# A change to a kernel

A Trainium2 kernel in Tile. Each change is traced through the code before it is run; then its result is given, and at the end why.

## The inputs

From the reference program:

~~~python
D_MODEL = 1024
BATCH = 1
SEQ = 1024
DEPTH = 1
DEC_BATCH = 1
DEC_SEQ = 256
PAST_LEN = 128
DN_HEADS = 4
DN_DK = 128
DN_DV = 128
DN_QK = DN_HEADS * DN_DK
DN_V = DN_HEADS * DN_DV
DN_CHUNK = 64
CONV_K = 5
DN_CONV_CH = 2 * DN_QK + DN_V
SG_GROUPS = 4
SG_GROUP_DIM = 128
SG_WIDTH = SG_GROUPS * SG_GROUP_DIM
SG_CHUNK = 128
N_MEM = 256
XA_HEADS = 4
XA_HEAD_DIM = D_MODEL // XA_HEADS
D_FF = ((8 * D_MODEL + 3 * 256 - 1) // (3 * 256)) * 256
N_IN = DN_CONV_CH + 4 * DN_HEADS + DN_V + 2 * SG_WIDTH + 2 * D_MODEL
EPS = 1e-6
kernel_name = 'hybrid_deltanet_gmlp_memxattn_encoder'
_drawn_inputs = setup_inputs
def setup_inputs(seed: int = 0) -> dict:
    key = jax.random.key(seed)
    ks = iter(jax.random.split(key, 48))
    f32 = jnp.float32
    nrm = lambda shape, fan: jax.random.normal(next(ks), shape, f32) * (fan ** -0.5)
    gain = lambda shape: 1.0 + 0.02 * jax.random.normal(next(ks), shape, f32)
    small = lambda shape: 0.02 * jax.random.normal(next(ks), shape, f32)
    nl = DEPTH
    a_log = jnp.log(jax.random.uniform(next(ks), (nl, 2, DN_HEADS), f32, 1.0, 16.0))
    dt = jnp.exp(jax.random.uniform(next(ks), (nl, 2, DN_HEADS), f32, np.log(1e-3), np.log(1e-1)))
    dt_bias = dt + jnp.log(-jnp.expm1(-dt))
    return {
        'x_prompt': jax.random.normal(next(ks), (BATCH, SEQ, D_MODEL), f32),
        'x_sample': jax.random.normal(next(ks), (DEC_BATCH, DEC_SEQ, D_MODEL), f32),
        'mem_prompt': jax.random.normal(next(ks), (BATCH, N_MEM, D_MODEL), f32),
        'mem_sample': jax.random.normal(next(ks), (DEC_BATCH, N_MEM, D_MODEL), f32),
        'norm_mix_w': gain((nl, D_MODEL)),
        'w_in': nrm((nl, D_MODEL, N_IN), D_MODEL),
        'conv_w': nrm((nl, CONV_K, DN_CONV_CH), CONV_K),
        'dn_a_log': a_log,
        'dn_dt_bias': dt_bias,
        'dn_norm_w': gain((nl, DN_DV)),
        'w_up_a': nrm((nl, DN_V, D_MODEL), DN_V),
        'sg_ln_w': gain((nl, SG_WIDTH)),
        'sg_ln_b': small((nl, SG_WIDTH)),
        'sg_w': nrm((nl, SG_GROUPS, SG_CHUNK, SG_CHUNK), SG_CHUNK),
        'sg_b': small((nl, SG_GROUPS, SG_CHUNK)),
        'w_up_b': nrm((nl, SG_WIDTH, D_MODEL), SG_WIDTH),
        'w_out': nrm((nl, D_MODEL, D_MODEL), D_MODEL),
        'norm_xa_w': gain((nl, D_MODEL)),
        'norm_mem_w': gain((nl, D_MODEL)),
        'xa_w_q': nrm((nl, D_MODEL, D_MODEL), D_MODEL),
        'xa_w_kv': nrm((nl, D_MODEL, 2 * D_MODEL), D_MODEL),
        'xa_w_o': nrm((nl, D_MODEL, D_MODEL), D_MODEL),
        'norm_ffn_w': gain((nl, D_MODEL)),
        'ffn_w_gate_up': nrm((nl, D_MODEL, 2 * D_FF), D_MODEL),
        'ffn_w_down': nrm((nl, D_FF, D_MODEL), D_FF),
        'final_norm_w': gain((D_MODEL,)),
    }
def setup_inputs(seed=0):
    import zlib
    import numpy as np
    out = dict(_drawn_inputs(seed))
    spreads = {}
    factors = {'norm_mix_w': 3.59,
     'dn_norm_w': 7.843,
     'sg_ln_w': 7.599,
     'sg_ln_b': 8.0,
     'sg_b': 8.0,
     'norm_xa_w': 8.0,
     'norm_mem_w': 8.0,
     'norm_ffn_w': 15.284,
     'final_norm_w': 7.883}
    for name, (base, spread) in spreads.items():
        noise = np.random.default_rng([zlib.crc32(name.encode()), seed]).standard_normal(out[name].shape)
        drawn = base * np.exp(spread * noise) if base else spread * noise
        out[name] = __import__('jax').numpy.asarray(drawn.astype(out[name].dtype))
    for name, factor in factors.items():
        out[name] = (out[name] * factor).astype(out[name].dtype)
    return out
~~~

## The kernel

This version passes the check below. Parts that the changes do not touch are left out, as marked.

~~~python
import math
from contextlib import ExitStack
import concourse.bass as bass
import concourse.tile as tile
from concourse import mybir
from concourse._compat import with_exitstack
F32 = mybir.dt.float32
F32R = mybir.dt.float32r
I32 = mybir.dt.int32
AF = mybir.ActivationFunctionType
ALU = mybir.AluOpType
AX = mybir.AxisListType
PSUM = bass.MemoryType.PSUM
DRAM = bass.MemoryType.DRAM
P = 128
D = 1024
KT = D // P
NP, NS = 1024, 256
NTOK = NP + NS
NCH = NTOK // P
# ... lines 21 to 24 left out
BLOCKS = ((0, 512), (512, 512), (1024, 256))
# ... lines 26 to 30 left out
S_MIX, S_XA, S_MEM, S_FFN, S_FIN, S_CONV, S_DNW, S_LNW, S_LNB = 0, 8, 16, 24, 32, 40, 100, 101, 105
# ... lines 32 to 36 left out
class Side:
    def __init__(self, gen, at):
        self.gen, self.at = gen, at
class Trunk:
    def __init__(self, ctx, tc, a):
        self.ctx, self.tc, self.a = ctx, tc, a
        self.nc = tc.nc
        self.clock = 0.0
        self.sides = []
        self.order, self.taken, self.split_done, self.loaded = [], 0, 0, 0
        self.raws, self.tiles = {}, {}
        self.pending = {}
        self.lo_vector = False
    def pump(self):
        for s in list(self.sides):
            while s.at <= self.clock:
# ... lines 53 to 58 left out
    def main(self, gen):
        for _ in gen:
            self.pump()
    def side(self, gen):
        s = Side(gen, self.clock)
        self.sides.append(s)
        return s
    def finish(self, *which):
        while any(s in self.sides for s in which):
            self.clock = max(self.clock, min(s.at for s in self.sides))
            self.pump()
    def until(self, s, ready):
        while not ready():
# ... lines 72 to 82 left out
    def mm3(self, ps, pairs, start=True, stop=True, more=False):
        last = len(pairs) - 1
        for i, (wh, wl, xh, xl) in enumerate(pairs):
            self.mm(ps, wh, xh, start and i == 0, False, more)
            self.mm(ps, wh, xl, False, False, more)
            self.mm(ps, wl, xh, False, stop and i == last, more)
            yield 0
    def tr(self, out, x, ident):
        self.clock += 64
        self.nc.tensor.transpose(out, x, ident)
    def split(self, hi, lo, src, eng=None):
        self.nc.scalar.activation(hi, src, AF.Copy)
        (eng or self.nc.vector).tensor_tensor(out=lo, in0=src, in1=f32(hi), op=ALU.subtract)
# ... lines 96 to 109 stand in the diff
            p = getattr(self, key)
            hi = p.tile([P, 1024], F32R, tag="whi", name="whi")
            lo = p.tile([P, 1024], F32R, tag="wlo", name="wlo")
            self.split(hi, lo, self.raws.pop(j), self.nc.vector if self.lo_vector else self.nc.gpsimd)
            self.tiles[j] = (hi, lo)
            self.split_done += 1
    def take(self):
        i = self.taken
        self.taken += 1
        self.split_w(i)
        self.load(i + 1)
        return self.tiles.pop(i)
    def ahead(self):
        self.split_w(self.taken)
        self.load(self.taken + 1)
@with_exitstack
def trunk_kernel(ctx: ExitStack, tc: tile.TileContext, a):
    nc = tc.nc
    V, S, G, T, SY = nc.vector, nc.scalar, nc.gpsimd, nc.tensor, nc.sync
    K = Trunk(ctx, tc, a)
    mm, mm3, tr, split = K.mm, K.mm3, K.tr, K.split
    def pool(name, bufs=1, **kw):
        if kw.get("space") != DRAM:
            kw["reuse_waits"] = "tile"
        return tc.tile_pool(name=name, bufs=bufs, **kw)
    cp = ctx.enter_context(pool("const"))
    wp = K.wp = ctx.enter_context(pool("w", 2))
    hp = ctx.enter_context(pool("h"))
    pm = ctx.enter_context(pool("pm", 4, space=PSUM))
    pq = ctx.enter_context(pool("pq", 4, space=PSUM))
    dp = ctx.enter_context(pool("dram", space=DRAM))
    ctx.enter_context(tc.manual_schedule(engines={nc.tensor.engine}))
# ... lines 142 to 144 left out
    for h in range(HEADS):
        for kind in range(3):
            plan.append(("conv", kind, h))
            plan += [("gate", i) for i in fills[n : n + FILL[h][kind]]]
            n += FILL[h][kind]
    plan += [("gate", i) for i in fills[n:]]
    order = [(a["w_u"][g], "wp") for g in range(4)]
    for job in plan:
        if job[0] == "conv":
            order.append((a["w_qkv"][job[1] * 4 + job[2]], "wp"))
        elif job[0] == "gate":
            order.append((a["w_g"][job[1]], "wp"))
    order += [(a["w_k"][m], "wp") for m in range(KT)]
# ... lines 158 to 167 stand in the diff
    tri = [cst[:, C_TRI + d * P : C_TRI + (d + 1) * P] for d in range(2)]
    neg = [cst[:, C_NEG + d * P : C_NEG + (d + 1) * P] for d in range(2)]
    m64, m128 = cst[:, C_M64 : C_M64 + P], cst[:, C_M128 : C_M128 + P]
    bdm = cst[:, C_BD : C_BD + 4]
    one = cst[:, C_ONE : C_ONE + 1]
    def bank(p=pq, tag="b"):
        return p.tile([P, 512], F32, tag=tag, name="bank")
    def wk(w, k, m=P):
        return w[0][:, k * m : (k + 1) * m], w[1][:, k * m : (k + 1) * m]
    def rsqrt(y, x, scratch):
        V.tensor_scalar(out=y.bitcast(I32), in0=x.bitcast(I32), scalar1=-0.5, scalar2=float(0x5F3759DF), op0=ALU.mult, op1=ALU.add)
        for _ in range(3):
            V.scalar_tensor_tensor(out=scratch, in0=y, scalar=-0.5, in1=x, op0=ALU.mult, op1=ALU.mult)
            V.tensor_tensor(out=scratch, in0=scratch, in1=y, op=ALU.mult)
            V.scalar_tensor_tensor(out=y, in0=scratch, scalar=1.5, in1=y, op0=ALU.add, op1=ALU.mult)
    class Norm:
        def __init__(self, p, n):
            self.p, self.n = p, n
            self.acc = p.tile([P, 512], F32, tag="nacc", name="nacc", bufs=2)[:, :n]
            self.k = 0
            self.apart = None
        def add(self, x, eng=None, apart=False):
            if apart:
                self.apart = self.p.tile([P, 512], F32, tag="nsq", name="nsq", bufs=3)[:, : self.n]
                S.activation(self.apart, x, AF.Square)
            elif self.k == 0:
                S.activation(self.acc, x, AF.Square)
            else:
                sq = self.p.tile([P, 512], F32, tag="nsq", name="nsq", bufs=3)[:, : self.n]
                S.activation(sq, x, AF.Square)
                (eng or V).tensor_tensor(out=self.acc, in0=self.acc, in1=sq, op=ALU.add)
            self.k += 1
        def rest(self, xk, wcol, sink, pace=1300, shared=(), lag=1500, ks=range(KT), inplace=False, ready=None, halves=1, lag2=2800):
            p, n = self.p, self.n
            nb = n // P
            yield lag
            pc = bank()
            parts = [self.acc[:, i * n : (i + 1) * n] for i in range(halves)]
            if self.apart is not None:
                parts.append(self.apart)
            for c in range(nb):
                for t in parts:
                    mm(pc[:, c : c + 1], t[:, c * P : (c + 1) * P], one, t is parts[0], t is parts[-1])
            y = p.tile([P, 4], F32, tag="nst", name="nst", bufs=2)[:, :nb]
            ms, sc = pc[:, 4 : 4 + nb], pc[:, 8 : 8 + nb]
            V.tensor_scalar(out=ms, in0=pc[:, :nb], scalar1=1.0 / D, scalar2=EPS, op0=ALU.mult, op1=ALU.add)
            rsqrt(y, ms, sc)
            yield lag2
            pb = bank()
            for c in range(nb):
                mm(pb[:, c * P : (c + 1) * P], y[:, c : c + 1].to_broadcast([P, P]), ident)
            while ready is not None and not ready():
                yield 300
            if shared:
                rb = self.acc
                S.activation(rb, pb[:, :n], AF.Copy)
            for k in ks:
                if k in shared:
                    S.activation(xk(k), xk(k), AF.Copy, scale=sm[:, wcol + k : wcol + k + 1])
                    G.tensor_tensor(out=xk(k), in0=xk(k), in1=rb, op=ALU.mult)
                    sink(k, xk(k))
                    continue
                t = xk(k) if shared or inplace else p.tile([P, 512], F32, tag="nsq", name="nt", bufs=3)[:, :n]
                V.scalar_tensor_tensor(out=t, in0=xk(k), scalar=sm[:, wcol + k : wcol + k + 1], in1=pb[:, :n], op0=ALU.mult, op1=ALU.mult)
                sink(k, t)
                yield pace * n / 512
    def norm(p, xk, n, wcol, sink, pace=1300, step=700, lag=1500):
        nm = Norm(p, n)
# ... lines 236 to 238 left out
        yield from nm.rest(xk, wcol, sink, pace, lag=lag)
    def to_h(h, b):
        return lambda k, t: split(h[b][0][:, k, :], h[b][1][:, k, :], t, V if k % 2 else G)
    def act_tiles(p=None):
        p = p or hp
        return [
            (
                p.tile([P, KT, n], F32R, tag=f"hi{b}", name=f"hi{b}"),
                p.tile([P, KT, n], F32R, tag=f"lo{b}", name=f"lo{b}"),
            )
            for b, (_, n) in enumerate(BLOCKS)
        ]
    def proj(ps, w, h, b, ks=range(KT)):
        if (id(h), b) in K.pending:
            K.finish(K.pending.pop((id(h), b)))
        hi, lo = h[b]
        yield from mm3(ps, [(*wk(w, k), hi[:, k, :], lo[:, k, :]) for k in ks], ks[0] == 0, ks[-1] == KT - 1)
    def tile_of(h, evac):
        w = K.take()
        for b, (t0, n) in enumerate(BLOCKS):
# ... lines 259 to 277 left out
        for i, raw in enumerate(raws):
            SY.dma_start(raw, a["w_sv"][half][:, i * 1056 : (i + 1) * 1056])
        return raws
    def sv_split(half, raws):
        lo = svp.tile([P, 8 * 264], F32R, tag="lo", name="svl")
        hi = svp.tile([P, 8 * 264], F32R, tag="hi", name="svh")
        for i, raw in enumerate(raws):
            sl = slice(i * 1056, (i + 1) * 1056)
            split(hi[:, sl], lo[:, sl], raw, V if i else G)
        sv.append((hi, lo))
    xs = hp.tile([P, KT, NS], F32, tag="lo1", name="xs")
# ... lines 289 to 328 left out
    V.tensor_scalar(out=h05, in0=sm[:, S_DNW : S_DNW + 9], scalar1=0.5, scalar2=None, op0=ALU.mult)
    dnw05, lnw05, lnb05 = h05[:, 0:1], h05[:, 1:5], h05[:, 5:9]
    def gelu2(p, ps, out, n, accum=None):
        t = p.tile([P, 512], F32, tag="gt", name="gt", bufs=3)[:, :n]
        S.activation(t, ps, AF.Square)
        V.scalar_tensor_tensor(out=t, in0=t, scalar=1.0 / GELU_C, in1=ps, op0=ALU.add, op1=ALU.mult)
        S.activation(t, t, AF.Tanh, scale=GELU_S * GELU_C)
        V.scalar_tensor_tensor(out=out, in0=t, scalar=1.0, in1=ps, op0=ALU.add, op1=ALU.mult, accum_out=accum)
    sp = ses.enter_context(pool("sg"))
    ab = sp.tile([P, NCH, 16], F32, name="ab")
# ... lines 339 to 350 left out
        V.tensor_tensor(out=mu[:, cs], in0=s0[:, cs], in1=s1[:, cs], op=ALU.add)
        V.tensor_scalar(out=scr[:, cs], in0=mu[:, cs], scalar1=-1.0 / 512, scalar2=None, op0=ALU.mult)
        V.tensor_scalar(out=mu[:, cs], in0=mu[:, cs], scalar1=1.0 / 512, scalar2=None, op0=ALU.mult)
# ... lines 354 to 356 left out
        V.tensor_scalar(out=var[:, cs], in0=var[:, cs], scalar1=1.0 / 512, scalar2=4.0 * EPS, op0=ALU.mult, op1=ALU.add)
# ... lines 358 to 376 left out
        V.tensor_tensor(out=r_, in0=ab[:, :, 8:16], in1=rows[:, 8:16].unsqueeze(1).to_broadcast([P, NCH, 8]), op=ALU.add)
        V.scalar_tensor_tensor(out=z, in0=r_, scalar=-1.0, in1=r_, op0=ALU.mult, op1=ALU.max)
        S.activation(z, z, AF.Exp, scale=-1.0)
        yield 1500
        V.tensor_scalar(out=s_, in0=z, scalar1=2.0, scalar2=None, op0=ALU.add)
        V.reciprocal(s_, s_)
        V.tensor_tensor(out=s_, in0=s_, in1=z, op=ALU.mult)
        V.tensor_tensor(out=q_, in0=s_, in1=s_, op=ALU.mult)
        V.tensor_scalar(out=p_, in0=q_, scalar1=1.0 / 17, scalar2=None, op0=ALU.mult)
        for j in (15, 13, 11, 9, 7, 5, 3):
            V.scalar_tensor_tensor(out=p_, in0=p_, scalar=1.0 / j, in1=q_, op0=ALU.add, op1=ALU.mult)
        V.scalar_tensor_tensor(out=p_, in0=p_, scalar=1.0, in1=s_, op0=ALU.add, op1=ALU.mult)
        V.tensor_scalar(out=r_, in0=r_, scalar1=0.0, scalar2=None, op0=ALU.max)
        V.scalar_tensor_tensor(out=p_, in0=p_, scalar=2.0, in1=r_, op0=ALU.mult, op1=ALU.add)
# ... lines 391 to 408 left out
    def sgv(b):
        if b < 2:
            K.until(norms, lambda: b in done)
        for half in (0, 1):
            w = sv[half]
            nv = 264 if half == 0 else 248
            for c in range(4 * b, min(4 * b + 4, NCH)):
                cs = slice((c % 4) * P, (c % 4 + 1) * P)
                hi, lo = x_h[b]
# ... lines 418 to 425 left out
                acc = (s0 if half == 0 else s1)[:, c : c + 1]
# ... lines 427 to 432 left out
        V.tensor_scalar(out=bias2, in0=bias2, scalar1=0.5, scalar2=None, op0=ALU.mult)
# ... lines 434 to 438 left out
        t0, n = BLOCKS[b]
        while lns[b] in K.sides:
# ... lines 441 to 449 left out
        V.tensor_tensor(out=ug, in0=ug, in1=mx, op=ALU.mult)
# ... lines 451 to 453 left out
        t0, n = BLOCKS[b]
        if len(ws) == g:
            ws.append(K.take())
        ps = bank(pm)[:, :n]
# ... lines 458 to 478 left out
    K.lo_vector = True
# ... lines 480 to 483 left out
        V.scalar_tensor_tensor(out=mine[:, i : i + 1], in0=bdm[:, x : x + 1], scalar=-1.0, in1=bdm[:, y : y + 1], op0=ALU.mult, op1=ALU.subtract)
    def gs():
        return qp.tile([P, 514], F32, tag="gs", name="gs", bufs=3)
    def conv_tile(kind, h, out):
        w = K.take()
        acc = qp.tile([P, NP], F32, tag=f"cv{kind}", name="acc", bufs=1 if kind == 2 else 2)
        wc = S_CONV + 5 * (kind * 4 + h)
        def conv(raw, dst, n):
            for j in range(5):
                wj = sm[:, wc + j : wc + j + 1]
                src = raw[:, j : j + n]
# ... lines 495 to 503 left out
        def after():
# ... lines 505 to 511 left out
            smp = gs()[:, :NS]
# ... lines 513 to 521 left out
        for b, (t0, n) in enumerate(BLOCKS):
# ... lines 523 to 540 left out
    def big(tag, bufs=1):
# ... lines 542 to 546 left out
    def dn_batch(bi, qkv, chains):
# ... lines 548 to 588 left out
        V.tensor_scalar(out=scr, in0=ssk, scalar1=4.0 * EPS, scalar2=None, op0=ALU.add)
        rsqrt(r, scr, r2)
        V.tensor_tensor(out=r2, in0=r, in1=r, op=ALU.mult)
        V.scalar_tensor_tensor(out=iv, in0=r, scalar=0.5, in1=scr, op0=ALU.mult, op1=ALU.mult)
# ... lines 593 to 596 left out
        for hf in range(2):
            hs = slice(4 * hf, 4 * hf + 4)
            pa = bank()
# ... lines 600 to 669 left out
        V.tensor_scalar(out=ssq, in0=pc[:, :8], scalar1=4.0 * EPS, scalar2=EPS * P, op0=ALU.add, op1=ALU.mult)
        V.tensor_tensor(out=X[0], in0=X[0], in1=X[1], op=ALU.add)
# ... lines 672 to 687 left out
        for x, src in ((1, 0), (0, 2)):
# ... lines 689 to 707 left out
        halves = [slice(4 * hf, 4 * hf + 4) for hf in range(2)]
# ... lines 709 to 814 left out
        V.scalar_tensor_tensor(out=ms, in0=sso, scalar=1.0 / P, in1=ssq, op0=ALU.mult, op1=ALU.add)
        rsqrt(t_, ms, sso)
        yield ROOT[bi]
        V.tensor_tensor(out=o, in0=o, in1=t_.unsqueeze(2).to_broadcast([P, 8, P]), op=ALU.mult)
# ... lines 819 to 832 left out
        S.activation(t, ps, AF.Tanh, scale=0.5)
# ... lines 834 to 840 left out
        for b, (t0, n) in enumerate(BLOCKS):
# ... lines 842 to 852 left out
            t = qp.tile([P, NP], F32, tag=f"cv{kind}", name="acc", bufs=1 if kind == 2 else 2)
# ... lines 854 to 856 left out
    def sample():
        yield from wait_for("vw", HEADS - 1)
        yield from dn_batch(HEADS, sample_qkv(), CHAINS)
# ... lines 860 to 878 left out
        raw = qp.tile([P, 518], F32, tag="craw", name="mraw", bufs=3)[:, :512]
# ... lines 880 to 883 left out
    mhi = hp.tile([P, KT, 512], F32R, tag="hi0", name="mhi")
    mlo = hp.tile([P, KT, 512], F32R, tag="lo0", name="mlo")
# ... lines 886 to 889 left out
    stage = hp.tile([P, 4, 512], F32, tag="lo2", name="stage")
# ... lines 891 to 898 left out
    def load_yb():
        for b, (t0, n) in enumerate(BLOCKS):
            hi, lo = yb_h[b]
            for k in range(4):
                raw = staging(n)
                SY.dma_start(raw, ybd[k, :, t0 : t0 + n])
                split(hi[:, k, :], lo[:, k, :], raw, V)
                yield 2000
    def mem_k(m):
        w = K.take()
        ps = bank(pm)
        for k in range(KT):
# ... lines 911 to 915 left out
            if k == 0:
                K.ahead()
# ... lines 918 to 920 left out
    def mem_v(h):
        pss = [bank(pm)[:, :256] for _ in range(4)]
        for i in range(2):
            w = K.take()
            for c in range(4):
                cs = slice(c * P, (c + 1) * P)
                for k in range(4):
                    wh, wl = wk(w, k, 256)
                    xh, xl = mhi[:, 4 * i + k, cs], mlo[:, 4 * i + k, cs]
                    for j, (l, r) in enumerate(((xh, wh), (xl, wh), (xh, wl))):
                        mm(pss[c], l, r, i == 0 and k == 0 and j == 0, i == 1 and k == 3 and j == 2)
                    yield 0
                if c == 0:
                    K.ahead()
                if i:
                    t = staging(256)
                    S.activation(t, pss[c], AF.Copy)
# ... lines 938 to 942 left out
    def gate_load():
        if len(gates) < len(jobs):
            m, b = jobs[len(gates)]
            t0, n = BLOCKS[b]
            tb = staging(n)
            SY.dma_start(tb, gtd[8 + m, :, t0 : t0 + n])
            gates.append(tb)
    def up_b():
        gate_load()
        for j, (m, b) in enumerate(jobs):
# ... lines 953 to 955 left out
            t0, n = BLOCKS[b]
            hi, lo = yb_h[b]
            ps = bank(pm)[:, :n]
            yield from mm3(ps, [(*half_wk(w, m % 2, k), hi[:, k, :], lo[:, k, :]) for k in range(4)])
            if m % 2 == 0 and b == 1:
                K.ahead()
            V.scalar_tensor_tensor(out=gates[j], in0=gates[j], scalar=1.0, in1=ps, op0=ALU.add, op1=ALU.mult)
            S.dma_start(tbd[m, :, t0 : t0 + n], gates[j])
    y_h = []
    ues = ExitStack()
    def load_ya():
        des.close()
        up = K.up = ues.enter_context(pool("up"))
        for b, (t0, n) in enumerate(BLOCKS):
# ... lines 970 to 978 stand in the diff
        def finish(b, k, t):
            hi, lo = y_h[b]
            V.tensor_tensor(out=t[0], in0=t[0], in1=t[1], op=ALU.mult)
            split(hi[:, k : k + 2, :], lo[:, k : k + 2, :], t[0], V)
        todo = [(b, k) for b in range(3) for k in (0, 2)]
        for i, x in enumerate(todo):
            load(*x)
            yield YA
# ... lines 987 to 992 stand in the diff
        for m in range(1, KT):
            yield from mem_k(m)
        for h in range(HEADS):
            yield from mem_v(h)
        yield from up_b()
    ya = None
    for _ in rest():
        K.pump()
        if ya is None and ("done", HEADS) in flags:
            ya = K.side(load_ya())
    K.finish(sides[HEADS])
# ... lines 1004 to 1023 stand in the diff
            merge_load()
            ta, tb = merged[j]
            hi, lo = y_h[b]
            ps = bank(pm)[:, : BLOCKS[b][1]]
            yield from mm3(ps, [(*half_wk(w, m % 2, k), hi[:, k, :], lo[:, k, :]) for k in range(4)])
# ... lines 1029 to 1036 stand in the diff
    x1d = dp.tile([P, KT, NTOK], F32, name="x1d")
    class OutProj:
        def __init__(self, src_h, hs):
            self.src, self.hs = src_h, hs
            self.ws = [K.take()]
            self.first = []
        def parts(self, m, b, ks, ps=None):
            ps = bank(pm)[:, : BLOCKS[b][1]] if ps is None else ps
            if m == len(self.ws):
                self.ws.append(K.take())
            yield from proj(ps, self.ws[m], self.src, b, ks)
            if (m, b) == (0, 0):
                K.ahead()
            self.first.append(ps)
# ... lines 1051 to 1053 left out
        def run(self, xsrc, scale, wcol, xpool, store, sinks=None, then=None, after=None):
            ps = (xpool,) * 3 if sinks is None else (x0p, xhp, xpool)
            x = [p.tile([P, KT, n], F32, tag=f"x{b}", name=f"x{b}") for b, (p, (_, n)) in enumerate(zip(ps, BLOCKS))]
            for ks in (slice(0, 2), slice(2, 8)):
                for b, (t0, n) in enumerate(BLOCKS):
                    SY.dma_start(x[b][:, ks, :], xsrc[:, ks, t0 : t0 + n])
            nms = [Norm(xpool, n) for _, n in BLOCKS]
            def evac(m, b, ps):
                V.scalar_tensor_tensor(out=x[b][:, m, :], in0=ps, scalar=scale, in1=x[b][:, m, :], op0=ALU.mult, op1=ALU.add)
                nms[b].add(x[b][:, m, :])
            begun, self.first = self.first, []
            for i, (m, b) in enumerate((m, b) for m in range(2) for b in range(3)):
                if i < len(begun):
                    yield from proj(begun[i], self.ws[m], self.src, b, range(KT - 2, KT))
                    evac(m, b, begun[i])
                else:
                    yield from self.parts(m, b, range(KT))
                    evac(m, b, self.first[-1])
                if (m, b) == (1, 0):
                    K.ahead()
            hs = self.hs
            for b, (t0, n) in enumerate(BLOCKS):
                for m in range(2, KT):
                    if b == 0:
                        self.ws.append(K.take())
                    ps = bank(pm)[:, :n]
                    yield from proj(ps, self.ws[m], self.src, b)
                    if b == 0 and m < KT - 1 or b == 2 and m == 6:
                        K.ahead()
                    evac(m, b, ps)
                    if b == 2 and after is not None:
                        after(m)
                if b == 0:
                    hs += act_tiles()
                if then is not None and b == 0:
                    then()
                if store is not None:
                    SY.dma_start(store[:, :, t0 : t0 + n], x[b])
                xk = lambda k, b=b: x[b][:, k, :]
                if sinks is None:
                    norm_b = nms[b].rest(xk, wcol, to_h(hs, b), 600)
                else:
                    norm_b = nms[b].rest(xk, wcol, sinks(b, hs), PACES[b], ks=range(KT) if b != 1 else SECOND_KS, inplace=True, lag2=LAGS2[b])
                K.pending[id(hs), b] = K.side(norm_b)
# ... lines 1098 to 1108 stand in the diff
    tq = qes.enter_context(pool("attq", 2, side="right"))
    tp = None
    def attend(h, qh, ql, kh, kl, vh, vl, o_h):
        es = {}
        def scores(b, c):
            g = 0 if b < 2 else 1
            t0 = BLOCKS[b][0]
            ts = slice(t0 + c * P, t0 + (c + 1) * P)
            ps = bank()[:, :NMEM]
            pairs = []
            for j in range(2):
                ms = slice(j * 512 + g * NMEM, j * 512 + (g + 1) * NMEM)
                pairs.append((qh[:, j, ts], ql[:, j, ts], kh[:, ms], kl[:, ms]))
            for _ in mm3(ps, pairs):
                pass
            st = tp.tile([P, 4], F32, tag="st", name="st", bufs=8)
            V.tensor_reduce(out=st[:, 0:1], in_=ps, axis=AX.X, op=ALU.max, negate=True)
            e = tp.tile([P, NMEM], F32, tag="e", name="e", bufs=6)
# ... lines 1127 to 1137 left out
        todo = [(b, c) for b, (_, n) in enumerate(BLOCKS) for c in range(0, n // P, 2)]
        yield some(todo)
        yield some(todo)
        for b, (t0, n) in enumerate(BLOCKS):
# ... lines 1142 to 1145 left out
            for j in range(2):
                for c in range(n // P):
                    tr(ppt[j][:, c * P : (c + 1) * P], es[b, c][:, j * P : (j + 1) * P], ident)
                split(pth[:, j, :n], ptl[:, j, :n], ppt[j][:, :n])
            yield some(todo) + A3
            for j in range(2):
                po = bank()[:, :n]
                pairs = []
                for mt in range(2):
                    vs = slice((2 * g + mt) * 256 + j * P, (2 * g + mt) * 256 + (j + 1) * P)
                    pairs.append((vh[:, vs], vl[:, vs], pth[:, mt, :n], ptl[:, mt, :n]))
                for _ in mm3(po, pairs):
                    pass
                if o_h is None:
                    oo = tp.tile([P, 512], F32, tag="oo", name="oo", bufs=2)[:, :n]
                    S.activation(oo, po, AF.Copy)
                    S.dma_start(od[2 * h + j, :, t0 : t0 + n], oo)
                else:
                    hi, lo = o_h[b]
                    split(hi[:, 2 * h + j, :], lo[:, 2 * h + j, :], po)
# ... lines 1166 to 1168 left out
    for h in range(HEADS):
        qh, ql = (tq.tile([P, 2, NTOK], F32R, tag=f"q{i}", name=f"q{i}") for i in range(2))
        def load_kv():
            kv = [tp.tile([P, 1024], F32R, tag=f"kv{i}", name=f"kv{i}", bufs=2) for i in range(4)]
            for i, src in enumerate((kd[2 * h : 2 * h + 2], vd[h])):
                raw = tp.tile([P, 1024], F32, tag="kraw", name="kraw", bufs=2)
                SY.dma_start(raw.rearrange("p (m n) -> p m n", m=src.shape[0]), src.rearrange("m p n -> p m n"))
                split(kv[2 * i], kv[2 * i + 1], raw, G)
# ... lines 1177 to 1179 left out
        for j in range(2):
            def evac(b, t0, n, ps):
                S.activation(qh[:, j, t0 : t0 + n], ps, AF.Copy, scale=1.0 / 16)
                V.scalar_tensor_tensor(out=ql[:, j, t0 : t0 + n], in0=ps, scalar=1.0 / 16, in1=f32(qh[:, j, t0 : t0 + n]), op0=ALU.mult, op1=ALU.subtract)
# ... lines 1184 to 1190 left out
        if h == HEADS - 1:
# ... lines 1192 to 1202 left out
            for b in range(3):
                hi, lo = o_h[b]
                for i in range(3):
                    sl = slice(2 * i, 2 * i + 2)
# ... lines 1207 to 1222 left out
    def sinks(b, hs):
        hi, lo = hs[b]
# ... lines 1225 to 1241 left out
    def pair_of(p):
        return tuple(p.tile([P, 1024], F32R, tag=tag, name=tag, bufs=2) for tag in ("whi", "wlo"))
    def gu_gate(f, eng=G):
# ... lines 1245 to 1247 left out
    def gu_sa(f):
# ... lines 1249 to 1251 left out
        hi, lo = gu_w[f, 1] = pair_of(wp)
# ... lines 1253 to 1257 left out
        G.tensor_tensor(out=s[:, 512:], in0=u[:, :512], in1=u[:, 512:], op=ALU.add)
        G.tensor_tensor(out=s[:, :512], in0=s[:, 512:], in1=g[:, :512], op=ALU.add)
        split(hi, lo, s, G)
        gu_w[f, "s2"] = s[:, :512]
    def gu_sb(f):
        g, u = gu_raw[f]
        hi, lo = gu_w[f, 2] = pair_of(wp)
# ... lines 1265 to 1269 left out
        G.tensor_tensor(out=s[:, :512], in0=g[:, :512], in1=u[:, :512], op=ALU.add)
        G.tensor_tensor(out=s[:, 512:], in0=gu_w[f, "s2"], in1=g[:, 512:], op=ALU.add)
# ... lines 1272 to 1284 left out
    class Two:
        def __init__(self):
            self.parts = []
# ... lines 1288 to 1291 left out
    K.wx = tpool
    b12, r2 = ((Two(), Two()) for _ in range(2))
    def after(m):
        room = tuple(tpool.tile([P, 1024], F32R, tag=t, name=t) for t in ("whi", "wlo"))
# ... lines 1296 to 1306 left out
    room, x1 = op.x[0], op.x[1]
# ... lines 1308 to 1328 left out
    def make_t34():
# ... lines 1330 to 1336 left out
        t4.extend(fp.tile([P, 4, 512], F32R, tag=f"t4{i}", name=f"t4{i}") for i in "hl")
# ... lines 1338 to 1343 left out
    def copied(ps, t=None, first=False):
# ... lines 1345 to 1353 left out
    def silu2(src, n=512):
        t = ff(x2p, "nsq", "t", n, 3)
        S.activation(t, src, AF.Tanh, scale=0.5)
        V.scalar_tensor_tensor(out=t, in0=t, scalar=1.0, in1=src, op0=ALU.add, op1=ALU.mult)
        return t
    def gate_of(ps, p):
        V.tensor_tensor(out=p, in0=p, in1=ps, op=ALU.add)
        return silu2(p)
    def times_up(t, u, dst, sign, out=None):
        out = t if out is None else out
        V.scalar_tensor_tensor(out=out, in0=u, scalar=sign, in1=t, op0=ALU.mult, op1=ALU.mult)
# ... lines 1365 to 1368 left out
    pending = {}
# ... lines 1370 to 1388 left out
        V.scalar_tensor_tensor(out=r, in0=r, scalar=-1.0, in1=t2, op0=ALU.mult, op1=ALU.subtract)
        SY.dma_start(gq[3, p], r)
        V.tensor_tensor(out=b12, in0=t2, in1=b12, op=ALU.subtract)
        SY.dma_start(gq[4, p], b12)
        V.scalar_tensor_tensor(out=t1, in0=r, scalar=-1.0, in1=t1, op0=ALU.mult, op1=ALU.subtract)
# ... lines 1394 to 1405 left out
    def b_load(j):
        if j >= 7 * len(bundles):
            return
        ph, i = divmod(j, len(bundles))
        ps = bundles[i]
# ... lines 1411 to 1414 left out
            raw = hp.tile([P, 4, 512], F32, tag="lo2" if j % 2 and j > 1 else "hi2", name="braw")
        SY.dma_start(raw[:, :n, :], gq[ph, ps].rearrange("k p t -> p k t"))
        b_raw[j] = raw
    def b_split(j):
        if j >= 7 * len(bundles):
            return
        ps = bundles[j % len(bundles)]
        t = hp.tile([P, 2, 4, 512], F32R, tag="lo0" if j % 2 else "hi0", name="bhl")
        n = ps.stop - ps.start
        raw = b_raw.pop(j)
        for x in ([0, 1] if n == 3 else [0, 2]):
            sl = slice(x, x + 1 if n == 3 and x == 0 else x + 2)
# ... lines 1427 to 1456 left out
            t = hp.tile([P, 4, 512], F32, tag="lo2", name="araw")
# ... lines 1458 to 1463 left out
    def sample(ps, w, ks):
        for j in ks:
            yield from mm3(ps, [(*wk(w, 4 * j + k), smp[j][0][:, k, :], smp[j][1][:, k, :]) for k in range(4)], j == 0, j == 1)
    smp = []
    def ff_first():
        gate, up_ = gu_w[0, 0], gu_w[0, 3]
        pa, pu, pb, pv = (bank(pm) for _ in range(4))
        for ps, w in ((pa, gate), (pu, up_)):
# ... lines 1472 to 1487 left out
        smp.extend(half(h3[2], i) for i in range(2))
# ... lines 1489 to 1496 left out
    def ff_up(f):
        w = lambda i: gu_w[f, i]
        second, last = f == 1, f == NFF - 1
        pa, pb = bank(pm), bank(pm)
        yield from gu_mm(pa, w(0), 0, b11, True)
        p1 = copied(pa, None, second)
# ... lines 1503 to 1520 left out
        V.tensor_tensor(out=c22, in0=c22, in1=pe, op=ALU.add)
# ... lines 1522 to 1538 left out
    def up():
# ... lines 1540 to 1551 left out
    wa, wb = w_tile(hp, "hi1"), w_tile(hp, "lo1")
# ... lines 1553 to 1558 left out
    def w_load(e, half, us):
        t, k = home[e][us[0]]
        lo, hi = units[us[0]].start, units[us[-1]].stop
        SY.dma_start(t[:, k : k + hi - lo, 512 * half : 512 * half + 512], w_dn[e][:, lo:hi, 512 * half : 512 * half + 512])
    def x2_load(b, half):
        t0, n = BLOCKS[b]
        SY.dma_start(x2[b][:, 4 * half : 4 * half + 4, :], x2d[:, 4 * half : 4 * half + 4, t0 : t0 + n])
    def a_prep(i):
        ph, u = divmod(i, len(units))
# ... lines 1568 to 1570 left out
        if ph == 0:
            src = early[u] if u in early else p(0, 0)
        elif ph == 1:
            src = p(1, 0)
        elif ph == 2:
            src = p(0, 1)
            V.tensor_tensor(out=src, in0=src, in1=p(1, 1), op=ALU.add)
        elif ph == 3:
            src = p(0, 1)
            V.tensor_tensor(out=src, in0=src, in1=p(0, 0), op=ALU.add)
        elif ph == 4:
            src = p(0, 0)
            V.tensor_tensor(out=src, in0=p(0, 1), in1=p(1, 1), op=ALU.subtract)
        elif ph == 5:
            src = p(0, 1)
            V.tensor_tensor(out=src, in0=src, in1=p(1, 0), op=ALU.add)
        else:
            src = p(1, 1)
# ... lines 1589 to 1602 left out
    def down_prompt():
# ... lines 1604 to 1607 left out
        for ph, (key, more, half, b, sign) in enumerate(STEPS):
# ... lines 1609 to 1618 left out
            final = (half, b) in ((0, 0), (1, 1), (0, 1), (1, 0)) and ph in (1, 4, 5, 6)
            def evac(m):
                x = x2[b][:, 4 * half + m, :]
                V.scalar_tensor_tensor(out=x, in0=ps[m], scalar=0.5 * sign, in1=x, op0=ALU.mult, op1=ALU.add)
                if final:
                    norms[b].add(x, G)
# ... lines 1625 to 1655 left out
        t0, n = BLOCKS[b]
# ... lines 1657 to 1661 left out
    def g_room(i, tag, n):
        t = hp.tile([P, 2, n, NS], F32R, tag=tag, name="gs")
        for k in range(i, min(i + n, NFF), 2):
            raw = x2p.tile([P, 512], F32, tag="nsq", name="graw", bufs=3).rearrange("p (k t) -> p k t", k=2)
            for x in range(2):
                SY.dma_start(raw[:, x, :], gsd[order_s[k + x]])
            sl = slice(k - i, k - i + 2)
# ... lines 1669 to 1682 left out
    def down_sample():
# ... lines 1684 to 1688 left out
        def prep(n):
            if n < 2 * NFF:
                half, i = divmod(n, NFF)
                e, p = (1, i) if i < PAIRS else (0, i - PAIRS)
                t, k = home[e][unit_of[p]]
                k += p - units[unit_of[p]].start
                split(his[n % 4], los[n % 4], t[:, k, 512 * half : 512 * half + 512], V)
        for n in range(4):
            prep(n)
        for half in range(2):
            ps = [bank(pm)[:, :NS] for _ in range(4)]
            def product(m, i):
                n = NFF * half + i
                sl = slice(m * P, (m + 1) * P)
# ... lines 1703 to 1720 left out
        for load in loads.pop(0):
# ... lines 1722 to 1739 left out
def _layout(inputs):
# ... lines 1741 to 1758 left out
    o["w_out"] = tiles(f["w_out"][0])
# ... lines 1760 to 1777 left out
    up = (i[:, None] <= i[None, :]).astype(np.float32)
# ... lines 1779 to 1808 left out
~~~

## The check

Each version is built for the chip and then run in the instruction-level simulator with its race detector on. The run must end, and the outputs must be finite and agree with the reference within bounds. A version can fail by a data race, a semaphore race, a deadlock, NaN or inf, wrong values, a read of memory that it has not written, or a refusal by the build. The simulator fills memory that was never written with NaN and refuses most reads of bytes that still belong to an earlier tile. Tile gives a tile its slot at its first write; tiles of one tag take their slots in the order in which the code first writes them, while other ready work may be reordered; a deadlock over slots is found when the kernel is built. The race detector takes semaphore waits and drains, with what follows from them, as order. Queue order serves between TensorE's matmuls and transposes, except in the row-tile case below; on another engine it does not order a compute instruction's write after an earlier compute instruction's read, whatever the distance. It also counts as data races, when nothing orders them, two engines on one PSUM bank and 32-partition quadrant, reads included; two matmuls from different row tiles of one tiling mode into one bank and quadrant; and two Pool instructions in which different Q7 cores both read or both write the same 16 partitions, the cores being counted from each operand's start partition. A wait on an engine's compute instruction covers its earlier compute instructions. Most reads of SBUF or PSUM bytes last written under another tensor's name are refused, padding included.

## Change 1, to the kernel above

~~~diff
--- before.py
+++ after.py
@@ -96,14 +96,14 @@
     def raw(self):
         return self.wp.tile([P, 1056], F32, tag="raw", name="raw")
     def load(self, i):
-        while self.loaded <= i and self.loaded < len(self.order):
+        while self.loaded <= i and self.loaded < self.stop:
             src = self.order[self.loaded][0]
             raw = self.raw()[:, :1024]
             self.nc.sync.dma_start(raw, src)
             self.raws[self.loaded] = raw
             self.loaded += 1
     def split_w(self, i):
-        while self.split_done <= i and self.split_done < len(self.order):
+        while self.split_done <= i and self.split_done < self.stop:
             j = self.split_done
             self.load(j)
             key = self.order[j][1]
@@ -158,10 +158,11 @@
     order += [(a["w_v"][h, i], "wp") for h in range(HEADS) for i in range(2)]
     order += [(a["w_ub"][m], "wp") for m in range(KT // 2)]
     order += [(a["w_ua"][m], "wp") for m in range(KT // 2)]
-    order += [(a["w_out"][m], "wp" if m < 2 else "wx") for m in range(KT)]
+    stops = [len(order)]
     order += [(a["w_q"][m], "wp") for m in range(KT)]
     order += [(a["w_o"][m], "wp" if m < 2 else "wx") for m in range(KT)]
-    K.order = order
+    stops.append(len(order))
+    K.order, K.stop = order, stops[0]
     cst = cp.tile([P, N_CONST], F32, name="cst")
     sm = cp.tile([P, N_SMALL], F32, name="sm")
     ident = cst[:, C_ID : C_ID + P]
@@ -970,9 +971,11 @@
             hi, lo = (up.tile([P, 4, n], F32R, tag=f"{x}{b}", name=f"y{x}{b}") for x in ("hi", "lo"))
             y_h.append((hi, lo))
         parts = []
+        tes_ = ExitStack()
+        ut = tes_.enter_context(pool("ut", 3))
         def load(b, k):
             t0, n = BLOCKS[b]
-            t = [up.tile([P, 2, 512], F32, tag=f"t{i}", name=f"t{i}", bufs=3)[:, :, :n] for i in range(2)]
+            t = [ut.tile([P, 2, 512], F32, tag=f"t{i}", name=f"t{i}")[:, :, :n] for i in range(2)]
             for x, src in zip(t, (yod, sgd)):
                 SY.dma_start(x, src[k : k + 2, :, t0 : t0 + n].rearrange("k p t -> p k t"))
             parts.append((b, k, t))
@@ -987,6 +990,7 @@
             if i:
                 finish(*parts[i - 1])
         finish(*parts[-1])
+        tes_.close()
     K.main(mem_k(0))
     K.side(load_yb())
     def rest():
@@ -1004,20 +1008,113 @@
     if ya is None:
         ya = K.side(load_ya())
     K.finish(ya)
-    m_h = act_tiles()
     up = K.up
     merged = []
+    mt = [hp.tile([P, KT, 512], F32, tag=tag, name="mt") for tag in ("hi0", "lo0")]
+    smp_h = tuple(hp.tile([P, KT, NS], F32R, tag=tag, name=tag) for tag in ("hi2", "lo2"))
     def merge_load():
         if len(merged) < len(jobs):
             m, b = jobs[len(merged)]
             t0, n = BLOCKS[b]
-            ta, tb = (up.tile([P, 512], F32, tag=f"g{x}", name=f"g{x}", bufs=6)[:, :n] for x in "ab")
+            ta, tb = (up.tile([P, 512], F32, tag=f"g{x}", name=f"g{x}", bufs=4)[:, :n] for x in "ab")
             SY.dma_start(ta, gtd[m, :, t0 : t0 + n])
             SY.dma_start(tb, tbd[m, :, t0 : t0 + n])
             merged.append((ta, tb))
+    class Seven:
+        def __init__(self, w, p, mt, smp):
+            self.w, self.p, self.mt, self.smp = w, p, mt, smp
+            self.raw = {}
+            self.forms = [hp.tile([P, 2, 4, 512], F32R, tag=tag, name="xf") for tag in ("hi1", "lo1")]
+            self.wf = {}
+        def room(self, key, dt=F32):
+            return self.p.tile([P, 1024], dt, tag=key, name=key)
+        def load(self, i, j, x, raw=None):
+            raw = self.room(f"r{i}{j}{x}") if raw is None else raw
+            SY.dma_start(raw.rearrange("p (m c) -> p m c", m=2), self.w[4 * j + 2 * x : 4 * j + 2 * x + 2, :, 512 * i : 512 * i + 512].rearrange("m p c -> p m c"))
+            self.raw[i, j, x] = raw
+        def wsplit(self, ph, src, x, eng, tags=None):
+            if x == 0:
+                self.wf[ph] = []
+            if ph in ("p1", "p6", "p7", "p3"):
+                hl = tuple(wp.tile([P, 1024], F32R, tag=tag, name=tag) for tag in ("whi", "wlo"))
+            else:
+                hl = tuple(self.room(tag, F32R) for tag in tags or (f"ah{x}", f"al{x}"))
+            split(*hl, self.raw[*src, x], eng)
+            self.wf[ph].append(hl)
+        def xq(self, i, t, x):
+            return self.mt[t][:, 4 * i + 2 * x : 4 * i + 2 * x + 2, :]
+        def xsplit(self, n, i, t, x, eng=None):
+            f = self.forms[n]
+            split(f[:, 0, 2 * x : 2 * x + 2, :], f[:, 1, 2 * x : 2 * x + 2, :], self.xq(i, t, x), eng or V)
+        def wsum(self, out, p, q, x, op):
+            G.tensor_tensor(out=self.raw[*out, x], in0=self.raw[*p, x], in1=self.raw[*q, x], op=op)
+        def xsum(self, out, p, q, x):
+            V.tensor_tensor(out=self.xq(*out, x), in0=self.xq(*p, x), in1=self.xq(*q, x), op=ALU.subtract)
+        def prep(self, ph, x):
+            w, sub = (0, 0), ALU.subtract
+            if ph == "p1":
+                self.wsplit(ph, (0, 0), x, V)
+            elif ph == "x1":
+                self.xsplit(0, 0, 0, x)
+            elif ph == "x5":
+                self.xsum((0, 0), (0, 1), (0, 0), x)
+                self.xsplit(1, 0, 0, x)
+            elif ph == "p5":
+                self.wsum((0, 1), (0, 1), (1, 1), x, ALU.add)
+                self.wsplit(ph, (0, 1), x, G)
+            elif ph == "c6":
+                self.wsum((0, 1), (0, 1), (0, 0), x, sub)
+                self.xsum((0, 0), (1, 1), (0, 0), x)
+            elif ph == "p6":
+                self.wsplit(ph, (0, 1), x, V)
+                self.xsplit(0, 0, 0, x)
+            elif ph == "c7":
+                self.wsum((0, 0), (1, 1), (0, 1), x, sub)
+                self.xsum((0, 1), (1, 1), (0, 1), x)
+            elif ph == "p2":
+                self.wsplit(ph, (1, 0), x, G)
+                self.xsplit(1, 1, 0, x)
+            elif ph == "c4":
+                self.xsum((0, 0), (1, 0), (0, 0), x)
+                self.wsum((1, 0), (1, 0), (0, 1), x, sub)
+            elif ph == "p7":
+                self.wsplit(ph, (0, 0), x, V)
+                self.xsplit(0, 0, 1, x)
+            elif ph == "p4":
+                self.wsplit(ph, (1, 1), x, G)
+                self.xsplit(1, 0, 0, x)
+            elif ph == "p3":
+                self.wsplit(ph, (1, 0), x, V)
+                self.xsplit(0, 1, 1, x)
+            elif ph == "s01":
+                self.wsplit(ph, (0, 1), x, G, (f"r11{x}", f"r01{x}"))
+        def lhs(self, ph, m, k):
+            sl = slice((m % 2) * 512 + k * P, (m % 2) * 512 + k * P + P)
+            return tuple(t[:, sl] for t in self.wf[ph][m // 2])
+        def prompt(self, ph, n, pss, start, evac):
+            f = self.forms[n]
+            for m in range(4):
+                yield from mm3(pss[m], [(*self.lhs(ph, m, k), f[:, 0, k, :], f[:, 1, k, :]) for k in range(4)], start, True, not start)
+                evac(m, pss[m])
+        def sample(self, ph, i, evac):
+            hi, lo = self.smp
+            for x in range(2):
+                ps = bank()
+                for m in (2 * x, 2 * x + 1):
+                    yield from mm3(ps[:, (m % 2) * NS : (m % 2 + 1) * NS], [(*self.lhs(ph, m, k), hi[:, 4 * i + k, :], lo[:, 4 * i + k, :]) for k in range(4)])
+                evac(x, ps)
+    wxs = ExitStack()
+    so = Seven(a["w_out"], wxs.enter_context(pool("wx", side="right")), mt, smp_h)
+    def both_of(*phs):
+        for ph in phs:
+            for x in range(2):
+                so.prep(ph, x)
     def up_a():
         for _ in range(3):
             merge_load()
+        for i, j in ((0, 1), (1, 1), (1, 0)):
+            for x in range(2):
+                so.load(i, j, x)
         for j, (m, b) in enumerate(jobs):
             if b == 0 and m % 2 == 0:
                 w = K.take()
@@ -1029,8 +1126,22 @@
             if m % 2 == 0 and b == 1:
                 K.ahead()
             V.scalar_tensor_tensor(out=ta, in0=ta, scalar=1.0, in1=ps, op0=ALU.add, op1=ALU.mult)
-            V.tensor_tensor(out=ta, in0=ta, in1=tb, op=ALU.add)
-            split(m_h[b][0][:, m, :], m_h[b][1][:, m, :], ta)
+            if b < 2:
+                V.tensor_tensor(out=mt[b][:, m, :], in0=ta, in1=tb, op=ALU.add)
+            else:
+                V.tensor_tensor(out=ta, in0=ta, in1=tb, op=ALU.add)
+                split(smp_h[0][:, m, :], smp_h[1][:, m, :], ta)
+            if (m, b) == (4, 2):
+                both_of("x1")
+            elif (m, b) == (5, 2):
+                both_of("x5")
+                for x in range(2):
+                    so.load(0, 0, x, K.raw()[:, :1024])
+            elif (m, b) == (6, 2):
+                both_of("p5")
+            elif (m, b) == (7, 0):
+                so.prep("p1", 0)
+        so.prep("p1", 1)
     K.main(up_a())
     K.lo_vector = False
     ues.close()
@@ -1098,11 +1209,66 @@
             self.x = x
     FIRST_PS = ((0, 0), (0, 1), (0, 2), (1, 0))
     h2 = []
-    x1s, wxs = ExitStack(), ExitStack()
+    x1s = ExitStack()
     x1p = x1s.enter_context(pool("x1"))
-    K.wx = wxs.enter_context(pool("wx", 6))
-    op = OutProj(m_h, h2)
-    K.main(op.run(a["xT"], 0.5, S_XA, x1p, x1d))
+    def out_proj():
+        x = [x1p.tile([P, KT, n], F32, tag=f"x{b}", name=f"x{b}") for b, (_, n) in enumerate(BLOCKS)]
+        for b in (2, 0, 1):
+            t0, n = BLOCKS[b]
+            SY.dma_start(x[b], a["xT"][:, :, t0 : t0 + n])
+        nms = [Norm(x1p, 512) for _ in range(2)]
+        def into(*dst):
+            def evac(m, ps):
+                for j, t, final in dst:
+                    d = x[t][:, 4 * j + m, :]
+                    V.scalar_tensor_tensor(out=d, in0=ps, scalar=0.5, in1=d, op0=ALU.mult, op1=ALU.add)
+                    if final:
+                        nms[t].add(d)
+            return evac
+        def into_s(j, final):
+            def evac(y, ps):
+                d = x[2][:, 4 * j + 2 * y : 4 * j + 2 * y + 2, :].rearrange("p k t -> p (k t)")
+                V.scalar_tensor_tensor(out=d, in0=ps, scalar=0.5, in1=d, op0=ALU.mult, op1=ALU.add)
+                if final:
+                    nms[2].add(d)
+            return evac
+        def norm_of(b):
+            t0, n = BLOCKS[b]
+            SY.dma_start(x1d[:, :, t0 : t0 + n], x[b])
+            nms[b].n = n
+            rest = nms[b].rest(lambda k: x[b][:, k, :], S_XA, to_h(h2, b), 600, halves=512 // n)
+            K.pending[id(h2), b] = K.side(rest)
+        pa = [bank(pm) for _ in range(4)]
+        both_of("c6")
+        yield from so.prompt("p1", 0, pa, True, into((0, 0, False)))
+        yield from so.sample("p1", 0, into_s(0, False))
+        both_of("p6")
+        pb = [bank() for _ in range(4)]
+        yield from so.prompt("p5", 1, pb, True, into((1, 1, False), (0, 1, False)))
+        both_of("p2", "c7")
+        yield from so.prompt("p6", 0, pa, False, into((0, 1, False)))
+        both_of("p7", "c4")
+        pb = [bank() for _ in range(4)]
+        yield from so.prompt("p2", 1, pb, True, into((0, 0, True)))
+        nms.append(Norm(x1p, 512))
+        yield from so.sample("p2", 1, into_s(0, True))
+        both_of("p4")
+        for y in range(2):
+            so.load(0, 1, y, K.raw()[:, :1024])
+        yield from so.prompt("p7", 0, pa, False, into((1, 1, True)))
+        both_of("p3", "s01")
+        yield from so.prompt("p4", 1, pa, False, into((1, 0, True)))
+        h2.extend(act_tiles())
+        norm_of(0)
+        K.stop = stops[1]
+        pb = [bank(pm) for _ in range(4)]
+        yield from so.prompt("p3", 0, pb, True, into((0, 1, True)))
+        norm_of(1)
+        K.ahead()
+        yield from so.sample("p4", 1, into_s(1, False))
+        yield from so.sample("s01", 0, into_s(1, True))
+        norm_of(2)
+    K.main(out_proj())
     wxs.close()
     od = dp.tile([6, P, NTOK], F32, name="od")
     tes, qes = ExitStack(), ExitStack()
~~~

### Trace

1. The diff, hunk by hunk.
 - `load`/`split_w` stop at `self.stop` instead of `len(self.order)`.
 - `order` loses `w_out`; `K.stop` starts at `stops[0]`.
 - `load_ya`: tags `t0`, `t1` move from `up` to a new pool `ut` (3 bufs), closed when `load_ya` ends.
 - `m_h` becomes `mt` (F32, tags `hi0`, `lo0`) and `smp_h` (`hi2`, `lo2`). `ga`/`gb` drop from 6 to 4 bufs. `Seven` holds forms in `hi1`/`lo1` and has a right-side pool `wx` with `rijx`, `ahx`, `alx`.
 - `up_a` writes `mt` or `smp_h` and starts preps at jobs (4,2), (5,2), (6,2) and (7,0).
 - `out_proj` replaces `OutProj.run` here: banks from `pm`/`pq`, three `Norm`s in `x1p` (`nacc` 2 bufs, `nsq` 3 bufs), and `K.stop` raised late.

2. Is the algebra a valid seven-product scheme? Let Aji be weight block (i, j) and Bit the activation block.
 - p1 = A00·B00. `x5` makes T1 = B01−B00, and `p5` uses S1 = A10+A11.
 - `c6` makes S2 = S1−A00 and T2 = B11−T1. `c7` makes A11−S2 = A00−A10 and B11−B01.
 - p2 = A01·B10. `c4` makes B10−T2 and A01−S2. p4 = A11·(B10−T2), p3 = (A01−S2)·B11.
 - `pa` accumulates p1, p1+p6, +p7, +p4.
 - C00 = p1+p2, C01 = (p1+p6)+p5+p3, C11 = (p1+p6+p7)+p5, C10 = p1+p6+p7+p4. These match the `into(...)` targets.
 - The sample takes A00, A01, A11, and A01's counterpart A10 through `s01`, after `so.load(0, 1, y, ...)` restores the block. The values hold.

3. Are the weight slices right? `load` places m-pair x with columns `512*i..` in a 2×512 row. `lhs` reads `(m % 2) * 512 + k * P` of `wf[ph][m // 2]`. For m=3, k=3 that is column 896 of tile 1, which is the intended block.

4. Do `whi`/`wlo` (2 bufs) cycle? p1 uses both slots and is last read in `so.sample("p1", ...)`, before `both_of("p6")`. p7 follows the p6 prompt, p3 follows the p7 prompt, and `K.ahead()` follows the p3 prompt. Tag `ah0`: p5, p2 (through its sample), p4, each prepared after its predecessor's last product. Each slot has a release that does not depend on the next tenant.

5. Raw slots: could `so.load(0, 0, x, K.raw()...)` find both occupied? At `stops[0]` no more order tiles load, and with jobs in m-major order the last `K.ahead()` split at (4,1) empties them. The jobs list itself is left out. The reload of (0,1) comes after `both_of("p7", "c4")`, the last reads of raw (0,0). `s01` then takes `r11x`, read last by p4's split, and `r01x`, read last by `c4`. These close.

6. `ga`/`gb` with 4 bufs: three preloaded, and at job j the load of j+3 leaves j..j+3 live, exactly four. Job j−1's users were all issued, so the next load has a slot.

7. Space. Relative to a known peak:
 - The old out-projection held x 40960, `nacc` 4096, `nsq` 6144, and `wx` 6×8192 = 49152 bytes, 100352 for these.
 - The new `up_a` peak holds y 40960, `ga`/`gb` 16384, `wx` 10×4096 = 40960, 98304 in all.
 - `const`, `w` and `hp` are common to both, with `hp` at the same tag sizes. The new peak is at least 2048 bytes lower, so it fits where the old one did.

8. PSUM: `pa` takes all four `pm` banks for p1..p4, and `pb` draws from `pq`. After p4, `pb` takes `pm` for p3. `sample` uses `bank()` one at a time. Accumulation without `first_mm` on `pa` is intended: TensorE wrote those columns in p1, which per the Trainium skill's PSUM page leaves the bits set so later products add. V only reads `pa` between, ordered by dependencies. No further matmul clears those banks in between.

9. Now the norms. `Norm.__init__` has `tag="nacc", name="nacc", bufs=2`, and three norms share it. In which order are the three accumulators first written?
 - p2: `into((0, 0, True))` calls `nms[0].add`. m=0 has `self.k == 0`, so `S.activation(self.acc, x, AF.Square)` takes slot one for acc0. m=1..3 use `nsq` tiles, freed by V's adds.
 - `so.sample("p2", 1, into_s(0, True))`: `nms[2].add` at y=0 takes slot two for acc2. y=1 uses one `nsq` tile, which is freed.
 - p7: `into((1, 1, True))` is the first `nms[1].add`, because p5 and p6 passed `False`. acc1 is third and both slots are held.

10. When can a slot come back? acc0's last reader is the `mm(pc[...], t[...], one, ...)` in `rest`, created by `norm_of(0)` after p4; it needs all eight of `nms[0]`'s adds. acc2's last use is later still, after `s01`. So p7's m=0 Square waits for acc0's release. Waiting alone is not fatal, since other ready work may pass it. The old code likewise had acc2 third, with a single blocked `nsq` tile.

11. What does the wait hold in the new order? p7's m=1, 2, 3 each write an `nsq` tile by `S.activation(sq, x, AF.Square)`, followed by V's `in0=self.acc, in1=sq` add. Those adds need acc1, which has no slot. So three `nsq` tiles stay live, and `bufs=3` is the whole tag.

12. Then p4: `into((1, 0, True))` calls `nms[0].add` with k = 4. It needs a fourth `nsq` tile, queued behind p7's three. None is freed until acc1 is written; acc1 waits for acc0; acc0 is released only after the p4 adds that need `nsq`. The circle is:
 - acc1's first write ← release of acc0;
 - release of acc0 ← `nms[0]`'s adds for p4;
 - those adds ← an `nsq` slot;
 - that slot ← V's add into acc1.

13. Can an escape exist? acc2's slot needs `into_s(1, True)`, whose `nms[2].add` also wants `nsq`, later in the same order. Reordering ready work does not help, because tiles of one tag are first written in code order. `add` is called without `apart`, so no other buffer is used. Creating `nms[2]` late, by `nms.append(Norm(x1p, 512))`, does not set the order; the first writes do, and acc1's comes last.

14. Remaining places: `h2` takes `hi0`/`lo0` after p3's `xsplit` and `hi1`/`lo1` after the p3 prompt, and `K.pending` is keyed as `proj` expects. No earlier race or unwritten read appears on the printed lines. The slot cycle is certain on every schedule and would be met when the kernel is built. The forecast is a deadlock over `nacc` and `nsq`.

Verdict before the run: it deadlocks (chance of passing: 7 in 100).

### Result

The version deadlocked.

~~~text
DeadlockException: Deadlock detected!
Tile nacc_9851 (needed by I-10272, InstActivation from kernel.py::195) is waiting for a slot of tag 'nacc' (without tag= or offset=, a tile's tag is its name) of pool 'x1' (bufs=2); all of that tag's slots are held by nacc_10186, nacc_9850.
Tile raw_10761 (needed by I-10762, InstDMACopy from kernel.py::102) is waiting for a slot of tag 'raw' (without tag= or offset=, a tile's tag is its name) of pool 'w' (bufs=2); all of that tag's slots are held by raw_10535, raw_10541.
Tile whi_10537 (needed by I-10539, InstActivation from kernel.py::94) is waiting for a slot of tag 'whi' (without tag= or offset=, a tile's tag is its name) of pool 'w' (bufs=2); all of that tag's slots are held by whi_10321, whi_10327.
Tile nsq_10354 (needed by I-10355, InstActivation from kernel.py::198) is waiting for a slot of tag 'nsq' (without tag= or offset=, a tile's tag is its name) of pool 'x1' (bufs=3); all of that tag's slots are held by nsq_10286, nsq_10302, nsq_10318.
If the tiles on a line above must be live at the same time, raise bufs= for their tag or give some of them another tag.
  line 1969, in kernel: with _tile.TileContext(nc) as tc:
~~~

## Why change 1 failed

Another version passed the same check. Against the failing version:

~~~diff
--- before.py
+++ after.py
@@ -182,9 +182,9 @@
             V.tensor_tensor(out=scratch, in0=scratch, in1=y, op=ALU.mult)
             V.scalar_tensor_tensor(out=y, in0=scratch, scalar=1.5, in1=y, op0=ALU.add, op1=ALU.mult)
     class Norm:
-        def __init__(self, p, n):
+        def __init__(self, p, n, bufs=2):
             self.p, self.n = p, n
-            self.acc = p.tile([P, 512], F32, tag="nacc", name="nacc", bufs=2)[:, :n]
+            self.acc = p.tile([P, 512], F32, tag="nacc", name="nacc", bufs=bufs)[:, :n]
             self.k = 0
             self.apart = None
         def add(self, x, eng=None, apart=False):
@@ -1216,7 +1216,7 @@
         for b in (2, 0, 1):
             t0, n = BLOCKS[b]
             SY.dma_start(x[b], a["xT"][:, :, t0 : t0 + n])
-        nms = [Norm(x1p, 512) for _ in range(2)]
+        nms = [Norm(x1p, 512, 3) for _ in range(3)]
         def into(*dst):
             def evac(m, ps):
                 for j, t, final in dst:
@@ -1250,7 +1250,6 @@
         both_of("p7", "c4")
         pb = [bank() for _ in range(4)]
         yield from so.prompt("p2", 1, pb, True, into((0, 0, True)))
-        nms.append(Norm(x1p, 512))
         yield from so.sample("p2", 1, into_s(0, True))
         both_of("p4")
         for y in range(2):
~~~

Three `Norm`s share tag `nacc`, which has `bufs=2`, and Tile gives slots in first-write order. p2 writes `nms[0].acc` (nacc_9850). The p2 sample writes `nms[2].acc` (nacc_10186). p7's `nms[1].add` then needs nacc_9851 and finds both slots held.

p7's m = 1, 2, 3 still write `nsq` tiles, and their adds wait for acc1. Those are the three held tiles nsq_10286, nsq_10302 and nsq_10318. p4's `nms[0].add` needs a fourth, nsq_10354. acc0 is released only after `rest`, which needs those p4 adds, so the circle closes. The `raw` and `whi` lines are likely consequences: `K.ahead()` queues behind the stalled p3 work.

The previous kernel also put three accumulators on two slots. Its loop over `m in range(2)` left only one `nsq` tile blocked, so two stayed free to finish block 0 and release acc0.

The repair passes `bufs` into `Norm` and creates all three with 3. Every accumulator then has its own slot, for 2048 bytes more. That removes the wait and is a cure. Dropping the late `append` only moves the creation. The rule, slots at first write in code order, is stated with the check; the holders come from the message.

On a chip. The build stops while the instructions are being ordered, so no program exists and nothing reaches a chip.

The trace in hindsight. Steps 9 to 12 decided it: acc2 takes the second slot before acc1, p7's three squares fill `nsq`, and p4 needs a fourth. The message names exactly these holders. The recounts agree: 98304 against 100352 bytes in step 7, and eight adds for `nms[0]`. Step 5 rested on the left-out order of `jobs`. The repaired version's pass settles the remaining doubts on space, raw slots and accumulation in `pa`, for the check only. The trace did not foresee the `whi` and `raw` waits, which are likely downstream.

To carry over. When a change reorders the work of several accumulators sharing one tag, list their first writes against `bufs`, then count the scratch tiles that the blocked accumulator pins and check that the one holding a slot can still finish with the rest.
